# A change to a kernel

A Trainium2 kernel in raw Bass. Each change is traced through the code before it is run; then its result is given, and at the end why.

## The inputs

From the reference program:

~~~python
D_MODEL = 2048
BATCH = 1
SEQ = 256
DEPTH = 2
EXPAND = 2
D_INNER = EXPAND * D_MODEL
PLE_DIM = 256
N_MIXERS = 2
POOL_WINDOWS = (2, 4, 8, 16)
N_POOL_GROUPS = len(POOL_WINDOWS)
POOL_GROUP_DIM = D_INNER // N_POOL_GROUPS
LRU_HEADS = 16
LRU_BLOCK = D_INNER // LRU_HEADS
CONV_WIDTH = 4
LRU_C = 8.0
RMS_EPS = 1e-6
N_POOL_LAYERS = (DEPTH + 1) // 2
N_LRU_LAYERS = DEPTH // 2
MLA_HEADS = 8
MLA_NOPE = 128
MLA_ROPE = 64
MLA_QK = MLA_NOPE + MLA_ROPE
MLA_V = 128
MLA_Q_RANK = 512
MLA_KV_RANK = 512
MLA_WIDTH = MLA_HEADS * MLA_V
ROPE_THETA = 10000.0
Q_BLOCK = 128
SGU_GROUPS = 8
SGU_CHUNK = 128
SGU_WIDTH = 1024
SGU_GROUP_DIM = SGU_WIDTH // SGU_GROUPS
GLA_HEADS = 4
GLA_DK = 128
GLA_DV = 256
GLA_GATE_RANK = 16
GLA_TAU = 16.0
GLA_CHUNK = 128
GLA_WIDTH = GLA_HEADS * GLA_DV
N_BRANCH = 3
BRANCH_WIDTH = 1024
EPS = 1e-6
IN_COLS = sum(IN_SIZES)
IN_SPLITS = tuple(int(c) for c in np.cumsum(IN_SIZES)[:-1])
_drawn_inputs = setup_inputs
def setup_inputs(seed=0):
    out = dict(first_inputs(seed))
    for name, value in second_inputs(seed + 1).items():
        if name != "x":
            out[name + "_2"] = value
    return out
def setup_inputs(seed=0):
    import zlib
    import numpy as np
    out = dict(_drawn_inputs(seed))
    spreads = {}
    factors = {'conv_b': 3.203,
     'lru_ba': 8.0,
     'lru_bx': 8.0,
     'g_ple_in': 3.72,
     'norm_g_2': 8.0,
     'mla_cq_norm_2': 8.0,
     'mla_ckv_norm_2': 8.0,
     'mla_w_uq_2': 3.654,
     'mla_q_norm_2': 8.0,
     'mla_k_norm_2': 8.0,
     'sgu_v_norm_2': 8.0,
     'sgu_b_s_2': 8.0,
     'gla_w_a2_2': 5.455,
     'gla_b_a_2': 8.0,
     'gla_o_norm_2': 8.0}
    for name, (base, spread) in spreads.items():
        noise = np.random.default_rng([zlib.crc32(name.encode()), seed]).standard_normal(out[name].shape)
        drawn = base * np.exp(spread * noise) if base else spread * noise
        out[name] = __import__('jax').numpy.asarray(drawn.astype(out[name].dtype))
    for name, factor in factors.items():
        out[name] = (out[name] * factor).astype(out[name].dtype)
    return out
~~~

## The kernel

This version passes the check below. Parts that the changes do not touch are left out, as marked.

~~~python
from contextlib import ExitStack, contextmanager
import numpy as np
import concourse.bass as bass
from concourse import mybir
P = 128
T = 256
D = 2048
DI = 4096
ND = D // P
NI = DI // P
PLE = 256
NP_ = PLE // P
UNIT_TILES = 8
UNIT = UNIT_TILES * P
# ... lines 15 to 20 stand in the diff
TAPS = 4
HEADS = 16
A_HEADS, NOPE, ROPE, RANK = 8, 128, 64, 512
QK = NOPE + ROPE
G_HEADS, G_DK, G_TAU, LEVELS = 4, 128, 16.0, 8
# ... lines 26 to 29 left out
LRU_C = 8.0
# ... lines 31 to 37 left out
class Stage:
    def __init__(self, name, products, turns, readers):
        self.name, self.products, self.turns, self.readers = name, products, turns, readers
# ... lines 41 to 43 left out
            tile += p.depth
            p.last_unit = (tile - 1) // UNIT_TILES
        assert tile % UNIT_TILES == 0
        self.units = tile // UNIT_TILES
        self.width = len(products)
# ... lines 49 to 54 stand in the diff
    def __init__(self, sem):
        self.sem, self.base, self.step, self.turn, self.per = sem, 0, 0, 0, 0
    def link(self, eng, ins):
        ins.then_inc(self.sem, 1)
        self.step += 1
        eng.wait_ge(self.sem, self.base + self.turn * self.per + self.step)
    @contextmanager
    def loop(self, turn, count, per):
        self.base += self.step
        self.step, self.turn, self.per = 0, turn, per
        yield
        assert self.step == per, (self.step, per)
        self.base += count * per
        self.step, self.turn, self.per = 0, 0, 0
def wait(eng, sem, value):
    if not isinstance(value, int) or value > 0:
        eng.wait_ge(sem, value)
CHANNELS = (
    [(f"g_pre{l}", ND) for l in range(2)] + [(f"g_post{l}", ND) for l in range(2)]
    + [(f"g_ple_in{l}", ND) for l in range(2)] + [(f"g_ple_out{l}", ND) for l in range(2)]
# ... lines 75 to 92 left out
def build(nc, weights, x_in, p_in, channels, inv_counts, tables, positions, w_a2, w_s, b_s, x_scratch,
          out):
    with ExitStack() as ctx:
        def sb(name, shape, dt=F32, into=ctx):
            return into.enter_context(nc.sbuf_tensor(name, shape, dt))
        def sem(name):
            return ctx.enter_context(nc.semaphore(name))
# ... lines 100 to 103 left out
        val = sb("val", [P, 4, T])
# ... lines 105 to 112 left out
        ones_col, eps_col, eps4_col = power[:, 2:3], power[:, 3:4], power[:, 1:2]
        chan = sb("chan", [P, N_CHANNELS])
        lru_act1 = sb("lru_act1", [P, 4, T])
        with ExitStack() as temps:
            taps_in = sb("taps_in", [P, 2, PAD + T], F32, temps)
            p_raw = sb("p_raw", [P, NP_, T], F32, temps)
            lru_act = [sb("lru_act0", [P, 4, T], F32, temps), lru_act1]
            lru_a = sb("lru_a", [P, 2, T], F32, temps)
            decay = sb("decay", [P, NI], F32, temps)
# ... lines 122 to 127 left out
        with ExitStack() as block1:
            inner = sb("inner", [P, NI, 2 * T], F32R, block1)
            wide = sb("wide", [P, NI, T], F32, block1)
# ... lines 131 to 188 left out
        banks = ctx.enter_context(nc.psum_tensor("banks", [P, BANKS, 2 * T], F32))
        ms_bank = ctx.enter_context(nc.psum_tensor("ms_bank", [P, 2 * T], F32))
        pm = ctx.enter_context(nc.psum_tensor("pm", [P, 3, 2 * T], F32))
        raw_in = [sem(f"raw_in{s}") for s in range(SLOTS)]
        hi_done, lo_done, pe_mark = sem("hi_done"), sem("lo_done"), sem("pe_mark")
        dve_read, act_read = sem("dve_read"), sem("act_read")
        act_ready, res_ready = sem("act_ready"), sem("res_ready")
# ... lines 196 to 203 left out
        lru_root, lru_p, lru_at, lru_m, lru_b, lru_y = (
            sem("lru_root"), sem("lru_p"), sem("lru_at"), sem("lru_m"), sem("lru_b"),
# ... lines 206 to 227 left out
        dve_chain, pool_chain = Chain(sem("dve_chain")), Chain(sem("pool_chain"))
        def col(name, m, n=1):
            c = COLUMN[name]
            return chan[:, bass.ds(m + c, n)] if not isinstance(m, int) else chan[:, c + m:c + m + n]
        from_xs = lambda turn, k: xs[:, k, :]
        from_inner = lambda turn, k: inner[:, k, :]
        stages = []
        def stage(name, products, turns, signals, count=None, unroll=False, readers=None):
            s = Stage(name, products, turns, readers or "D" * len(products))
# ... lines 237 to 242 stand in the diff
                stage("window", [Product(ND, from_xs) for _ in range(4)], NI // 4, "p")
                stage("pooled", [Product(8, lambda turn, k: inner[:, turn * 8 + k, :])
                                 for _ in range(8)], NI // 8, "")
                stage("silu", [Product(ND, from_xs) for _ in range(4)], NI // 4, "t q p")
            else:
                stage("conv", [Product(ND, from_xs) for _ in range(4)], NI // 4, "q p")
                lru = []
                for h in range(4):
                    lru += [Product(2, lambda turn, k, h=h: inner[:, turn * 8 + 2 * h + k, :])
                            for _ in range(4)] + [Product(ND, from_xs) for _ in range(2)]
                stage("lru", lru, HEADS // 4, "t q p", count=NI,
                      readers="AAAADD" * 4)
            stage("squared", [Product(NI, from_inner) for _ in range(4)], ND // 4, "p", readers="AAAA")
            stage("plain", [Product(NP_, from_xs) for _ in range(16)], 1, "", readers="A" * 16)
            stage("gate", [Product(ND, from_xs) for _ in range(4)], ND // 4, "t q p")
        for layer in (2, 3):
            four = lambda: [Product(ND, from_xs) for _ in range(4)]
            stage("latent", four(), 2, "t q p", unroll=True)
            stage("rope_k", [Product(ND, from_xs)], 1, "", unroll=True)
            stage("gqk", four(), 2, "")
            stage("gv", four(), 2, "")
            stage("uq", [Product(4, lambda turn, k: latent[:, k, :]) for _ in range(12)], 1, "",
                  unroll=True)
            stage("ukv", [Product(4, lambda turn, k: latent[:, 4 + k, :]) for _ in range(16)], 1, "",
                  unroll=True)
            stage("za", four(), 2, "t q p")
            stage("zc", four(), 2, "t q p")
            stage("vb", four(), 2, "t q p", unroll=True)
            stage("ub", four(), 2, "t q", unroll=True)
            stage("zb", four(), 2, "t q p")
            mix = []
            for _ in range(4):
                for branch in range(3):
                    mix.append(Product(ND, from_xs))
                    mix.append(Product(8, lambda turn, k, b=branch: y_abc[:, 8 * b + k, :]))
            stage("mix", mix, ND // 4, "t q p")
            stages[-1].counts = {"t": 3 * ND, "q": ND, "p": ND}
            stage("wo", [Product(ND, lambda turn, k: merged[:, k, :]) for _ in range(4)], ND // 4, "")
        COUNTED = {"t": act_ready, "q": res_ready, "p": pool_done}
        unit0 = bank0 = mark0 = 0
# ... lines 283 to 288 stand in the diff
            bank0 += s.turns * s.width
            mark0 += s.turns * len(s.marks)
            for e in read0:
                read0[e] += s.turns * s.readers.count(e)
            for c in s.signals.split():
                base[c] += s.counts.get(c, s.count)
# ... lines 295 to 305 left out
        ends = {(s.layer, s.name): s.end for s in stages}
        named = {(s.layer, s.name): s for s in stages}
        block = ctx.enter_context(nc.Block())
        @block.sync
        def _(sp):
            def load(n, slot):
                if isinstance(n, int) and n >= n_units:
# ... lines 313 to 318 left out
            for s in stages:
                def turn(i):
# ... lines 321 to 323 left out
                static = 1 if s is stages[-1] else 0
                if s.turns - static > 1:
                    with sp.Fori(0, s.turns - static) as i:
                        turn(i)
                    if static:
                        turn(s.turns - 1)
# ... lines 330 to 338 stand in the diff
            last = 1 if s is stages[-1] else 0
            n = s.turns - 1 - last
            if n > 0:
                with eng.Fori(1, n + 1) as i:
                    if chain is not None:
                        with chain.loop(i - 1, n, per):
                            turn(i)
                    else:
                        turn(i)
            if last:
                turn(s.turns - 1)
        def used(s, i, u):
            return i * len(s.marks) + (s.mark0 + s.marks_to((u + 1) * UNIT_TILES))
        def used_before(s, i, u):
            if u:
                return used(s, i, u - 1)
            if isinstance(i, int) and i == 0:
# ... lines 356 to 359 left out
            return i * len(s.marks) + (s.mark0 + s.marks_to(p.first_tile + p.depth))
        READ = {"D": dve_read, "A": act_read}
        def read_of(s, i, j):
            e = s.readers[j]
# ... lines 364 to 381 stand in the diff
        def _(pe):
# ... lines 383 to 389 stand in the diff
                    k = 0
                    while k < p.depth:
                        u, c = divmod(p.first_tile + k, UNIT_TILES)
                        n = min(p.depth - k, UNIT_TILES - c)
# ... lines 394 to 397 left out
                        for t in range(n):
# ... lines 399 to 402 left out
                            nc.tensor.matmul(bank, w_hi[:, slot, w], x[:, 0:T], start=(k + t == 0), stop=False)
                            nc.tensor.matmul(bank, w_hi[:, slot, w], x[:, T:2 * T], start=False, stop=False)
                        if c == 0:
                            pe.wait_ge(lo_done, unit)
                        for t in range(n):
                            w = slice((c + t) * P, (c + t + 1) * P)
                            ins = nc.tensor.matmul(bank, w_lo[:, slot, w], p.operand(i, k + t)[:, 0:T],
# ... lines 410 to 485 left out
            def attention_start(c):
                pe.wait_ge(att_rsq, c + 1)
                pe.wait_ge(gla_normed, (c + 1) * G_HEADS)
                for r in range(4):
                    pe.wait_ge(att_qsq, 4 * c + r + 1)
                    half = r % 2
                    for tb in range(2):
# ... lines 493 to 498 left out
                        for h in range(4):
                            ins = nc.tensor.matmul(pm[:, 2, at + h:at + h + 1], q_sq[:, h, tok],
                                                   ones_col, start=False,
# ... lines 502 to 517 left out
            def attention_scores(c, h):
# ... lines 519 to 525 left out
                for tb in range(2):
                    keys = slice(0, (tb + 1) * P)
                    o_ = pm[:, 0, 0:P] if tb == 0 else pm[:, 0, P:3 * P]
# ... lines 529 to 585 left out
            for n, s in enumerate(stages):
                l = s.layer
                ready = hook = None
                if s.name in ("window", "conv", "latent"):
                    ready = lambda k, f=feeds: pe.wait_ge(xs_ready, f * ND + k + 1)
                    hook = lambda f=feeds: mean_square_x(l, "enter", f)
                    feeds += 1
                elif s.name == "gate":
                    ready = lambda k, f=feeds: pe.wait_ge(xs_ready, f * ND + k + 1)
                    hook = lambda f=feeds: mean_square_x(l, "ple", f)
                    feeds += 1
                elif s.name == "squared":
                    ready = lambda k, b=stages[n - 1].base["p"]: pe.wait_ge(pool_done, b + k + 1)
                elif s.name == "plain":
                    ready = lambda k: pe.wait_ge(p_ready, l * NP_ + k + 1)
                elif s.name == "wo":
                    ready = lambda k, b=stages[n - 1].base["p"]: pe.wait_ge(pool_done, b + k + 1)
                if s.name in ("lru", "mix"):
                    pe.wait_ge(pool_done, s.base["p"])
                if s.name in ("uq", "ukv"):
                    pe.wait_ge(res_ready, ends[l, "latent"]["q"])
                def turn(i):
                    if s.name == "pooled":
# ... lines 609 to 615 stand in the diff
                if s.name == "rope_k":
                    pe.wait_ge(pool_done, s.base["p"])
                    mean_square(l, "cq", [acc[:, :]])
                    mean_square(l, "ckv", [acc_kv[:, :]])
                if s.name == "gqk":
# ... lines 621 to 631 left out
        def _(sc):
            def split_hi(n, slot, free):
                if isinstance(n, int) and n >= n_units:
# ... lines 635 to 637 left out
                nc.scalar.activation(w_hi[:, slot, :], raw[:, slot, :], ACT.Copy).then_inc(hi_done, 1)
            def feed(f, gain, first):
                for b in range(4):
# ... lines 641 to 644 left out
                    elif f == 5:
                        sc.wait_ge(*read_of(named[2, "wo"], b, 3))
                    else:
                        sc.wait_ge(x_updated, (f - 1) * 4 + b + 1)
                    for k in range(4 * b, 4 * b + 4):
                        nc.scalar.activation(xs[:, k, 0:T], x_buf[:, k, :], ACT.Copy,
                                             scale=col(gain, k)).then_inc(x_hi, 1)
# ... lines 652 to 664 left out
            def read_turned(c, use, dest, scale=None):
                for r in range(4):
# ... lines 667 to 671 left out
                    else:
                        ins = nc.scalar.activation(d, pm[:, r % 2, :], ACT.Copy,
                                                   scale=scale[:, r // 2:r // 2 + 1])
                    ins.then_inc(turn_read, 1)
            def gla_forget(c):
# ... lines 677 to 679 left out
                nc.scalar.activation(g_e, g_e, ACT.Ln, bias=ones_col).then_inc(gla_exp, 1)
            def gla(c):
                read_turned(c, 0, g_v)
                def decay(n):
# ... lines 684 to 687 left out
                    nc.scalar.activation(d, d, ACT.Exp, scale=-1.0).then_inc(gla_decay, 1)
# ... lines 689 to 698 left out
            def attention(c):
# ... lines 700 to 707 left out
                for r in range(2):
                    sc.wait_ge(att_spread, 2 * c + r + 1)
                    for b in range(2):
                        at = 4 * r + 2 * b
                        nc.scalar.activation(k_rstd[:, at:at + 2, :].rearrange("p a b -> p (a b)"),
                                             pm[:, b, :], ACT.Copy, scale=float(D)).then_inc(att_krstd, 1)
                def copy_out(h):
                    sc.wait_ge(att_o, c * A_HEADS + h + 1)
                    nc.scalar.activation(q_buf[:, h, :], pm[:, 2, 0:T], ACT.Copy).then_inc(att_done, 1)
                for h in range(A_HEADS + 2):
                    g = c * A_HEADS + h
                    if h < A_HEADS:
                        sc.wait_ge(att_max, g + 1)
                        for tb in range(2):
                            span = slice(0, P) if tb == 0 else slice(P, 3 * P)
                            nc.scalar.activation(probs[h % 2][:, span], att_s[h % 2][:, span], ACT.Exp,
                                                 scale=q_scale[:, tb * 8 + h:tb * 8 + h + 1],
# ... lines 725 to 729 left out
                    if 1 <= h <= A_HEADS:
                        sc.wait_ge(att_turned, g)
                        nc.scalar.activation(probs_t, pm[:, 1, 0:3 * P], ACT.Copy).then_inc(att_pt, 1)
# ... lines 733 to 740 left out
            nc.scalar.activation(tiny[:, 1, :], col("lru_L", 0, NI), ACT.Abs).then_inc(decay_e, 1)
            sc.wait_ge(decay_e, 1)
            nc.scalar.activation(tiny[:, 0, :], tiny[:, 1, :], ACT.Exp, scale=-1.0).then_inc(decay_e, 1)
            feeds = gelus = 0
            for n, s in enumerate(stages):
# ... lines 746 to 753 left out
                if s.name == "squared":
                    sc.wait_ge(res_ready, s.base["q"])
# ... lines 756 to 759 left out
                    nc.scalar.activation(xs[:, 0:NP_, 0:T], p_raw[:], ACT.Copy).then_inc(p_hi, 1)
# ... lines 761 to 776 left out
                if s.name == "vb":
                    sc.wait_ge(res_ready, s.base["q"])
                    sc.dma_start(w_st, w_s[l - 2]).then_inc(sgu_in, 16)
                    sc.dma_start(b_st, b_s[l - 2]).then_inc(sgu_in, 16)
                def head(i, h):
                    m = i * 8 + 2 * h
                    t = i * 4 + h
                    for j in range(4):
# ... lines 785 to 792 stand in the diff
                            .then_inc(act_read, 1)
# ... lines 794 to 808 stand in the diff
                        split_hi(i * s.units + n_, n_ % SLOTS, used_before(s, i, u))
                        if s.name == "lru":
                            h, q = divmod(u, 5)
                            if q == 0:
                                head(i, h)
                            elif q == 1:
                                if not (isinstance(i, int) and i == h == 0):
# ... lines 816 to 821 left out
                        for j, p in enumerate(s.products):
                            if p.last_unit != u:
                                continue
                            if s.name in ("squared", "plain"):
# ... lines 826 to 833 stand in the diff
                                root(l, "ple" if s.name == "gate" else "enter")
                            m = i * s.width + j
                            if s.name == "latent":
                                sc.wait_ge(*read_of(s, i, j))
                                nc.scalar.activation(latent[:, m, 0:T], val[:, j % 4, :], ACT.Copy,
                                                     scale=col(("cq_g%d" if m < 4 else "ckv_g%d")
# ... lines 840 to 842 left out
                            if s.name == "mix" and j % 2 == 0:
                                slot = (j // 2) % 2
                                sc.wait_ge(*read_of(s, i, j))
                                nc.scalar.activation(act[:, slot, :], val[:, 2 * slot, :], ACT.Tanh,
                                                     scale=0.5).then_inc(act_ready, 1)
                            if s.name in ("silu", "gate", "za", "zc", "zb"):
                                sc.wait_ge(*read_of(s, i, j))
                                wait(sc, pool_done, m + (s.base["p"] - 3))
                                nc.scalar.activation(act[:, j % 4, :], val[:, j % 4, :], ACT.Tanh,
                                                     scale=0.5).then_inc(act_ready, 1)
                def tanh_z(i, h, j):
                    z = i * 8 + 2 * h + j
                    sc.wait_ge(*read_of(s, i, 6 * h + 4 + j))
# ... lines 856 to 858 left out
                def gelu_tanh(m):
                    sc.wait_ge(inner_ready, gelus * 8 + m + 1)
                    a = act[:, m % 4, :]
                    nc.scalar.activation(a, a, ACT.Tanh, scale=GELU_A).then_inc(act_ready, 1)
# ... lines 863 to 879 left out
            sc.wait_ge(*read_end(stages[-1]))
# ... lines 881 to 883 left out
        def _(ve):
            link = lambda ins: dve_chain.link(ve, ins)
            def split_lo(n, slot):
                if isinstance(n, int) and n >= n_units:
                    return
                ve.wait_ge(hi_done, n + 1)
                nc.vector.tensor_tensor(w_lo[:, slot, :], raw[:, slot, :], w_hi[:, slot, :].bitcast(F32),
# ... lines 891 to 897 stand in the diff
                nc.vector.reciprocal(dest[:, 0:T], rms[:]).then_inc(rstd_ready, 1)
                ve.wait_ge(rstd_ready, q + 1)
            def feed(f, gain, residual):
                if residual is not None:
                    source, res_gain, l, which = residual
                    norm(l, which, rstd_r)
                def lows(b):
                    for k in range(4 * b, 4 * b + 4):
                        ve.wait_ge(x_hi, f * ND + k + 1)
                        nc.vector.scalar_tensor_tensor(
                            out=xs[:, k, T:2 * T], in0=x_buf[:, k, :], scalar=col(gain, k),
                            in1=xs[:, k, 0:T].bitcast(F32), op0=ALU.mult, op1=ALU.subtract)\
                            .then_inc(xs_ready, 1)
                for b in range(4):
                    if residual is not None:
                        r4 = source[:, 4 * b:4 * b + 4, :]
                        link(nc.vector.tensor_tensor(
                            r4, r4, rstd_r[:, None, :].broadcast_to([P, 4, T]), ALU.mult))
# ... lines 916 to 959 left out
            def gla(c):
# ... lines 961 to 973 left out
                def difference(n):
                    h, half = divmod(n, 2)
                    b_ = b_cum[:, h, :]
# ... lines 977 to 1034 left out
            def attention(c):
# ... lines 1036 to 1066 left out
                def softmax_start(h):
                    g, s_, slot = c * A_HEADS + h, att_s[h % 2], h % 2
# ... lines 1069 to 1097 left out
            def spatial_gate(c):
# ... lines 1099 to 1104 left out
                for g in range(S_GROUPS):
                    ve.wait_ge(sgu_mix, c * S_GROUPS + g + 1)
                    nc.vector.scalar_tensor_tensor(
# ... lines 1108 to 1110 left out
                        op0=ALU.mult, op1=ALU.add).then_inc(sgu_read, 1)
# ... lines 1112 to 1122 left out
            nc.vector.tensor_scalar(half_b[:, 0, :], col("lru_ba", 0, NI), 0.5, None, ALU.mult)
            nc.vector.tensor_scalar(half_b[:, 1, :], col("lru_bx", 0, NI), 0.5, None, ALU.mult)\
                .then_inc(consts_ready, 1)
            for n in range(LOOKAHEAD):
                split_lo(n, n % SLOTS)
            ve.wait_ge(decay_e, 2)
            e, s2, s_, t_ = (tiny[:, j, :] for j in range(4))
            link(nc.vector.tensor_scalar(t_, e, 2.0, None, ALU.add))
# ... lines 1131 to 1138 stand in the diff
                l = s.layer
                if s.name == "za":
                    ve.wait_ge(att_done, (l - 1) * A_HEADS)
                if n:
                    wait(ve, pool_done, s.base["p"])
                if s.name in ("window", "conv"):
                    feed(feeds, f"g_pre{l}", (gated, "g_ple_out0", 0, "gate") if l else None)
                    feeds += 1
                if s.name == "conv":
# ... lines 1148 to 1163 left out
                def first(i, j):
# ... lines 1165 to 1173 left out
                    elif s.name == "pooled":
                        nc.vector.tensor_scalar(wide[:, m, :], product(s, i, j), col("pool_b", m),
                                                col("pool_scale", m), ALU.add, ALU.mult)\
                            .then_inc(dve_read, 1)
                    elif s.name in ("silu", "gate", "za", "zc", "zb", "vb", "ub", "latent"):
# ... lines 1179 to 1183 left out
                    elif s.name in ("rope_k", "gqk", "gv", "uq", "ukv"):
# ... lines 1185 to 1189 left out
                        r_ = {"uq": rstd_r, "ukv": rstd_kv}.get(s.name, rstd_x)
                        nc.vector.tensor_tensor(dest, source, r_[:], ALU.mult).then_inc(dve_read, 1)
                    elif s.name == "mix":
                        pair, q = i * (s.width // 2) + j // 2, j // 2
                        v, a = val[:, 2 * (q % 2) + j % 2, :], act[:, q % 2, :]
                        if j % 2 == 0:
                            nc.vector.tensor_tensor(v, product(s, i, j), rstd_x[:], ALU.mult)\
                                .then_inc(dve_read, 1)
                            return
                        m, branch = i * 4 + q // 3, q % 3
                        sum_ = act[:, 2 + (q // 3) % 2, :]
                        ve.wait_ge(act_ready, pair + (s.base["t"] + 1))
                        if branch == 0:
                            wait(ve, pool_done, m + (s.base["p"] - 1))
                        nc.vector.scalar_tensor_tensor(
                            out=v if branch else sum_, in0=a, scalar=1.0, in1=product(s, i, j),
                            op0=ALU.add, op1=ALU.mult).then_inc(dve_read, 1)
                        if branch:
                            ve.wait_ge(*read_of(s, i, j))
                            ins = nc.vector.tensor_tensor(sum_, sum_, v, ALU.add)
                        if branch == 2:
                            ins.then_inc(res_ready, 1)
                    elif s.name == "wo":
                        nc.vector.scalar_tensor_tensor(
                            out=x_buf[:, m, :], in0=product(s, i, j), scalar=0.5, in1=x_buf[:, m, :],
                            op0=ALU.mult, op1=ALU.add).then_inc(dve_read, 1)
                    elif s.name == "conv":
# ... lines 1217 to 1219 left out
                        ve.wait_ge(*read_of(s, i, j))
                        o_ = wide[:, m, :]
# ... lines 1222 to 1230 left out
                        ins.then_inc(res_ready, 1)
                def second(i, j):
# ... lines 1233 to 1240 left out
                    elif s.name == "latent":
                        ve.wait_ge(act_ready, m + (s.base["t"] + 1))
                        nc.vector.scalar_tensor_tensor(
# ... lines 1244 to 1246 left out
                            .then_inc(res_ready, 1)
                    elif s.name in ("silu", "za", "zc", "zb"):
# ... lines 1249 to 1252 left out
                        nc.vector.scalar_tensor_tensor(out=a, in0=a, scalar=0.5, in1=y[:, m, :],
                                                       op0=ALU.mult, op1=ALU.mult).then_inc(res_ready, 1)
                    elif s.name == "gate":
                        ve.wait_ge(act_ready, m + (s.base["t"] + 1))
                        nc.vector.scalar_tensor_tensor(
                            out=gated[:, m, :], in0=a, scalar=1.0, in1=gated[:, m, :],
                            op0=ALU.add, op1=ALU.mult).then_inc(res_ready, 1)
                def gelu(m):
                    v, a = val[:, m % 4, :], act[:, m % 4, :]
                    ve.wait_ge(act_ready, m + (s.base["t"] + 1))
                    if s.name == "vb":
                        ins = nc.vector.scalar_tensor_tensor(out=s_v[:, m, :], in0=a, scalar=1.0, in1=v,
                                                             op0=ALU.add, op1=ALU.mult)
                    else:
                        link(nc.vector.scalar_tensor_tensor(out=a, in0=a, scalar=1.0, in1=v,
                                                            op0=ALU.add, op1=ALU.mult))
                        ins = nc.vector.scalar_tensor_tensor(
                            out=s_mix[:, m, :], in0=a, scalar=0.5, in1=s_mix[:, m, :], op0=ALU.mult,
                            op1=ALU.mult)
# ... lines 1272 to 1291 stand in the diff
                    t, m = i * 4 + h, i * 8 + 2 * h
                    ve.wait_ge(lru_b, t + 1)
                    for j in range(2):
                        ins = nc.vector.tensor_tensor_scan(
                            out=wide[:, m + j, :], data0=lru_a[:, j, :], data1=lru_act[h % 2][:, j, :],
                            initial=0.0, op0=ALU.mult, op1=ALU.add)
# ... lines 1298 to 1302 left out
                        .then_inc(dve_read, 1)
                def finish_z(i, h, j):
                    z = i * 8 + 2 * h + j
                    ve.wait_ge(act_ready, z + (s.base["t"] + 1))
# ... lines 1307 to 1314 stand in the diff
                    if q == 0:
                        if last:
                            scan(*last)
                    elif q == 1:
# ... lines 1319 to 1328 left out
                def turn(i):
                    for u in range(s.units):
                        n_ = s.unit0 + u + LOOKAHEAD
                        split_lo(i * s.units + n_, n_ % SLOTS)
                        if s.name == "lru":
                            lru_unit(i, u)
                            continue
                        for j, p in enumerate(s.products):
                            if p.last_unit == u:
                                first(i, j)
                                if s.name in ("vb", "ub"):
                                    if i * s.width + j >= 2:
# ... lines 1341 to 1347 stand in the diff
                    finish_z(s.turns - 1, 3, 0)
                    finish_z(s.turns - 1, 3, 1)
                elif s.name in ("window", "silu", "gate", "latent", "za", "zc", "zb"):
                    second(s.turns - 1, s.width - 1)
# ... lines 1352 to 1367 left out
        def _(gp):
            link = lambda ins: pool_chain.link(gp, ins)
            def feed(f):
                for b in range(4):
                    gp.wait_ge(x_sq, f * 4 + b + 1)
# ... lines 1373 to 1377 left out
                    gp.wait_ge(sq_added, f * 4 + b + 1)
# ... lines 1379 to 1382 left out
            gp.wait_ge(consts_ready, 1)
            gp.wait_ge(consts_in, 32)
            feeds = 0
            for n, s in enumerate(stages):
                l = s.layer
                if s.name in ("window", "conv"):
# ... lines 1389 to 1393 left out
                if s.name == "latent":
                    feed(feeds)
                    feeds += 1
                    if l == 2:
                        gp.wait_ge(rope_done, 2)
                    link(nc.gpsimd.memset(acc_kv[:], 0.0))
                if s.name in ("squared", "gate", "latent", "vb"):
                    before_ = {"squared": "out", "gate": "gate", "latent": "cq"}
                    if s.name == "vb":
                        gp.wait_ge(ms_ready, norms[l, "cq"] + 1)
                    else:
                        wait(gp, ms_ready, norms[l, before_[s.name]])
                    wait(gp, sgu_ms, l - 2)
                    link(nc.gpsimd.memset(acc[:], 0.0))
                def post(i, j, group=None):
                    m = i * (4 if s.name == "mix" else s.width) + j
                    wait(gp, pool_done, m + s.base["p"])
                    if s.name == "window":
                        x_ = win[:, j % 4, :]
                        gp.wait_ge(*read_of(s, i, j))
                        wait(gp, tile_split, m - 3)
                        src = x_
                        for level in range(group + 1):
                            dst = win[:, 4 + level % 2, :]
                            back = PAD - (1 << level)
                            link(nc.gpsimd.tensor_tensor(dst[:, PAD:], src[:, PAD:],
                                                         src[:, back:back + T], ALU.add))
# ... lines 1421 to 1425 left out
                    elif s.name in ("silu", "za", "zc", "zb"):
                        gp.wait_ge(res_ready, m + (s.base["q"] + 1))
                        first_tile = {"za": 0, "zb": 8, "zc": 16}.get(s.name)
                        split(inner[:, m, :] if s.name == "silu" else y_abc[:, m + first_tile, :],
                              act[:, j % 4, :])
                    elif s.name == "mix":
                        gp.wait_ge(res_ready, m + (s.base["q"] + 1))
                        split(merged[:, m, :], act[:, 2 + j % 2, :])
                    elif s.name == "latent":
                        gp.wait_ge(*read_of(s, i, j))
                        a, sum_ = val[:, j % 4, :], (acc if m < 4 else acc_kv)[:]
                        link(nc.gpsimd.tensor_tensor(sq[:], a, a, ALU.mult))
                        nc.gpsimd.tensor_tensor(sum_, sum_, sq[:], ALU.add).then_inc(pool_done, 1)
                        gp.wait_ge(pool_done, m + (s.base["p"] + 1))
                    elif s.name == "conv":
                        gp.wait_ge(res_ready, m + (s.base["q"] + 1))
                        split(inner[:, m, :], wide[:, m, :])
                    elif s.name in ("squared", "gate"):
                        if s.name == "squared":
                            gp.wait_ge(*read_of(s, i, j))
                            a = o_buf[:, m, :]
                        else:
                            gp.wait_ge(res_ready, m + (s.base["q"] + 1))
                            a = gated[:, m, :]
                        link(nc.gpsimd.tensor_tensor(sq[:], a, a, ALU.mult))
                        nc.gpsimd.tensor_tensor(acc[:], acc[:], sq[:], ALU.add).then_inc(pool_done, 1)
                        gp.wait_ge(pool_done, m + (s.base["p"] + 1))
                def turn(i):
# ... lines 1454 to 1465 stand in the diff
                                gp.wait_ge(res_ready, z + (s.base["q"] + 1))
                                split(inner[:, z, :], act[:, j, :])
                    elif s.name in ("vb", "ub"):
                        for j in range(s.width):
                            gelu_inner(i * s.width + j)
                            if s.name == "vb" and i * s.width + j >= 2:
                                square_v(i * s.width + j - 2)
                    else:
                        for j in range(4 if s.name == "mix" else s.width):
                            post(i, j)
                def gelu_inner(m):
                    v, a = val[:, m % 4, :], act[:, m % 4, :]
                    gp.wait_ge(*read_of(s, m // 4, m % 4))
                    wait(gp, res_ready, m + (s.base["q"] - 3))
                    link(nc.gpsimd.tensor_tensor(a, v, v, ALU.mult))
                    link(nc.gpsimd.tensor_scalar(a, a, GELU_C, 1.0, ALU.mult, ALU.add))
                    nc.gpsimd.tensor_tensor(a, a, v, ALU.mult).then_inc(inner_ready, 1)
                def square_v(m):
                    gp.wait_ge(res_ready, m + (s.base["q"] + 1))
                    wait(gp, pool_done, m + s.base["p"])
                    link(nc.gpsimd.tensor_tensor(sq[:], s_v[:, m, :], s_v[:, m, :], ALU.mult))
                    nc.gpsimd.tensor_tensor(acc[:], acc[:], sq[:], ALU.add).then_inc(pool_done, 1)
                if s.name == "window":
                    for group in range(4):
# ... lines 1490 to 1493 left out
                            group_turn(0)
                            group_turn(1)
                        else:
                            with gp.Fori(2 * group, 2 * group + 2) as i:
# ... lines 1498 to 1504 stand in the diff
                    gp.wait_ge(sgu_var, l - 1)
                    nc.gpsimd.tensor_tensor(s_rstd, s_col, power[:, 0:1].broadcast_to([P, 2]), ALU.pow)\
                        .then_inc(sgu_rstd, 1)
                if s.name == "ukv":
                    gp.wait_ge(att_roped, l - 1)
                    for h in range(A_HEADS):
                        g, grp = (l - 2) * A_HEADS + h, h // 4
                        if h >= 2:
                            gp.wait_ge(att_scores, g - 1)
# ... lines 1514 to 1516 left out
                if s.name == "gv":
                    for n in range(2 * G_HEADS):
                        gp.wait_ge(gla_q, (l - 2) * 2 * G_HEADS + n + 1)
                        d = g_d[n % 2]
                        nc.gpsimd.tensor_tensor(
                            d, d, gqk[:, 4 + n // 2:5 + n // 2, :].broadcast_to([P, 4, T]), ALU.mult)\
# ... lines 1523 to 1588 left out
        parts += [tiles(w[:, part[n]]) for n in ("za", "zc", "vb", "ub", "zb")]
# ... lines 1590 to 1643 left out
~~~

## The check

Each version is built for the chip and then run in the instruction-level simulator with its race detector on. The run must end, and the outputs must be finite and agree with the reference within bounds. A version can fail by a data race, a semaphore race, a deadlock, NaN or inf, wrong values, a read of memory that it has not written, or a refusal by the build. The simulator fills memory that was never written with NaN and refuses most reads of bytes that still belong to an earlier tile.

## Change 1, to the kernel above

~~~diff
--- before.py
+++ after.py
@@ -15,6 +15,7 @@
 SLOTS = 4
 LOOKAHEAD = SLOTS - 1
 BANKS = 4
+LRU_BANKS = 6
 EPS = 1e-6
 POOL_WINDOWS = (2, 4, 8, 16)
 PAD = 16
@@ -49,6 +50,9 @@
         ends = {p.first_tile + p.depth for p in products}
         ends |= {(u + 1) * UNIT_TILES for u in range(self.units)}
         self.marks = sorted(ends)
+        self.n_banks = BANKS
+    def bank(self, j):
+        return (self.bank0 + j) % self.n_banks
     def marks_to(self, tile):
         return sum(m <= tile for m in self.marks)
 class Chain:
@@ -237,6 +241,7 @@
             s.layer, s.unroll = layer, unroll
             s.counts = {}
             s.signals, s.count = signals, count or turns * len(products)
+            s.n_banks = LRU_BANKS if name == "lru" else BANKS
             stages.append(s)
         for layer in range(2):
             if layer == 0:
@@ -283,6 +288,7 @@
         read0 = {"D": 0, "A": 0}
         base = dict.fromkeys(COUNTED, 0)
         for s in stages:
+            bank0 = 0 if s.name == "lru" else bank0
             s.unit0, s.bank0, s.base = unit0, bank0, dict(base)
             s.mark0, s.read0 = mark0, dict(read0)
             unit0 += s.turns * s.units
@@ -330,9 +336,9 @@
                 else:
                     for i in range(s.turns):
                         turn(i)
-        def run_stage(eng, s, turn, per=None, chain=None):
+        def run_stage(eng, s, turn, per=None, chain=None, unroll=False):
             turn(0)
-            if s.unroll:
+            if s.unroll or unroll:
                 for i in range(1, s.turns):
                     turn(i)
                 return
@@ -364,18 +370,26 @@
             return READ[e], i * s.readers.count(e) + (s.read0[e] + s.readers[:j + 1].count(e))
         def read_end(s):
             return read_of(s, s.turns - 1, s.width - 1)
+        def product_bank(s, j):
+            b = s.bank(j)
+            return banks[:, b, 0:T] if b < BANKS else pm[:, b - BANKS, 0:T]
         def occupant(s, i, j):
-            n = stages.index(s)
-            j -= BANKS
-            while j < 0:
-                if isinstance(i, int) and i == 0:
+            if not isinstance(i, int):
+                j -= s.n_banks
+                return (s, i, j) if j >= 0 else (s, i - 1, j + s.width)
+            n, b = stages.index(s), s.bank(j)
+            while True:
+                j -= 1
+                if j < 0:
+                    i, j = i - 1, s.width - 1
+                if i < 0:
                     n -= 1
-                    if n < 0:
+                    if n < 0 or (b >= BANKS and stages[n].n_banks <= b):
                         return None
                     s = stages[n]
-                    i = s.turns
-                i, j = i - 1, j + s.width
-            return s, i, j
+                    i, j = s.turns - 1, s.width - 1
+                if s.bank(j) == b:
+                    return s, i, j
         def before(s, i, j):
             return (i, j - 1) if j else (i - 1, s.width - 1)
         @block.tensor
@@ -383,7 +397,7 @@
             def products(s, i, ready=None, after_first=None):
                 tile = 0
                 for j, p in enumerate(s.products):
-                    bank = banks[:, (s.bank0 + j) % BANKS, 0:T]
+                    bank = product_bank(s, j)
                     held = occupant(s, i, j)
                     if held is not None:
                         pe.wait_ge(*read_of(*held))
@@ -609,7 +623,7 @@
                         pe.wait_ge(tile_split, i * 8 + 8)
                     static = isinstance(i, int) and i == 0
                     products(s, i, ready if static else None, hook if static else None)
-                run_stage(pe, s, turn)
+                run_stage(pe, s, turn, unroll=s.name == "mix")
                 if s.name in ("plain", "gate"):
                     pe.wait_ge(pool_done, s.end["p"])
                     mean_square(l, "out" if s.name == "plain" else "gate", [acc[:, :]])
@@ -785,8 +799,7 @@
                         sc.wait_ge(pe_mark, product_end(s, i, 6 * h + j))
                         if j == 0:
                             wait(sc, lru_y, t - 1)
-                        nc.scalar.activation(lru_act[h % 2][:, j, :], banks[:, (s.bank0 + 6 * h + j) % BANKS, 0:T],
-                                             ACT.Tanh, scale=0.5,
+                        nc.scalar.activation(lru_act[h % 2][:, j, :], product_bank(s, 6 * h + j), ACT.Tanh, scale=0.5,
                                              bias=half_b[:, j // 2, bass.ds(m + j % 2, 1)]
                                              if not isinstance(m, int) else
                                              half_b[:, j // 2, m + j % 2:m + j % 2 + 1])\
@@ -794,15 +807,15 @@
                 def head_decay(i, h):
                     t = i * 4 + h
                     sc.wait_ge(lru_p, t + 1)
-                    nc.scalar.activation(lru_a[:, :, :], val[:, 0:2, :], ACT.Exp, scale=-1.0)\
-                        .then_inc(lru_at, 1)
+                    nc.scalar.activation(lru_a[:, :, :], val[:, 0:2, :], ACT.Exp, scale=-1.0)
+                    nc.scalar.activation(val[:, 2:4, :], val[:, 0:2, :], ACT.Exp, scale=-2.0)
                     nc.scalar.activation(lru_act[h % 2][:, 0:2, :], val[:, 0:2, :], ACT.Tanh)\
                         .then_inc(lru_at, 1)
                 def head_root(i, h):
                     t = i * 4 + h
                     sc.wait_ge(lru_m, t + 1)
                     m_ = lru_act[h % 2][:, 0:2, :]
-                    nc.scalar.activation(m_, m_, ACT.Sqrt).then_inc(lru_root, 1)
+                    nc.scalar.activation(m_, m_, ACT.Sqrt, scale=1.0 / 16).then_inc(lru_root, 1)
                 def turn(i):
                     for u in range(s.units):
                         n_ = s.unit0 + u + LOOKAHEAD
@@ -826,8 +839,7 @@
                                 o_ = o_buf if s.name == "squared" else gated
                                 sc.wait_ge(pe_mark, product_end(s, i, j))
                                 m = i * s.width + j
-                                nc.scalar.activation(o_[:, m, :], banks[:, (s.bank0 + j) % BANKS, 0:T],
-                                                     ACT.Copy).then_inc(act_read, 1)
+                                nc.scalar.activation(o_[:, m, :], product_bank(s, j), ACT.Copy).then_inc(act_read, 1)
                                 continue
                             if (s.name in ("window", "conv", "latent", "gate")
                                     and isinstance(i, int) and i == j == 0):
@@ -891,7 +903,7 @@
                                         ALU.subtract).then_inc(lo_done, 1)
             def product(s, i, j):
                 ve.wait_ge(pe_mark, product_end(s, i, j))
-                return banks[:, (s.bank0 + j) % BANKS, 0:T]
+                return product_bank(s, j)
             def norm(l, which, dest):
                 q = norms[l, which]
                 ve.wait_ge(root_ready, q + 1)
@@ -1131,8 +1143,8 @@
             link(nc.vector.reciprocal(t_, t_))
             link(nc.vector.tensor_tensor(s_, e, t_, ALU.mult))
             log1p_over_2(s_, s2, t_)
-            link(nc.vector.tensor_scalar(s_, col("lru_L", 0, NI), -LRU_C, 0.0, ALU.mult, ALU.max))
-            link(nc.vector.scalar_tensor_tensor(out=decay[:], in0=t_, scalar=2 * LRU_C, in1=s_,
+            link(nc.vector.tensor_scalar(s_, col("lru_L", 0, NI), -LRU_C / 2, 0.0, ALU.mult, ALU.max))
+            link(nc.vector.scalar_tensor_tensor(out=decay[:], in0=t_, scalar=LRU_C, in1=s_,
                                                 op0=ALU.mult, op1=ALU.add))
             feeds = gelus = 0
             for n, s in enumerate(stages):
@@ -1272,20 +1284,18 @@
                     ins.then_inc(res_ready, 1)
                 def gates(i, h):
                     t, m = i * 4 + h, i * 8 + 2 * h
-                    sig = lru_act[h % 2][:, :, :]
-                    ve.wait_ge(*read_of(s, i, 6 * h + 3))
-                    link(nc.vector.tensor_scalar(sig, sig, 0.5, 0.5, ALU.mult, ALU.add))
+                    ve.wait_ge(*read_of(s, i, 6 * h + 1))
                     for j in range(2):
                         d = decay[:, bass.ds(m + j, 1)] if not isinstance(m, int) else \
                             decay[:, m + j:m + j + 1]
-                        ins = nc.vector.tensor_scalar(val[:, j, :], sig[:, j, :], d, None, ALU.mult)
+                        ins = nc.vector.tensor_scalar(val[:, j, :], lru_act[h % 2][:, j, :], 1.0, d,
+                                                      ALU.add, ALU.mult)
                     ins.then_inc(lru_p, 1)
                 def one_minus_a2(i, h):
                     t = i * 4 + h
-                    ve.wait_ge(lru_at, t * 2 + 2)
-                    link(nc.vector.tensor_tensor(val[:, 0:2, :], lru_a[:, :, :], lru_a[:, :, :], ALU.mult))
+                    ve.wait_ge(lru_at, t + 1)
                     m_ = lru_act[h % 2][:, 0:2, :]
-                    nc.vector.scalar_tensor_tensor(out=m_, in0=val[:, 0:2, :], scalar=1.0, in1=m_,
+                    nc.vector.scalar_tensor_tensor(out=m_, in0=val[:, 2:4, :], scalar=1.0, in1=m_,
                                                    op0=ALU.add, op1=ALU.mult)\
                         .then_inc(lru_m, 1)
                 def scan(i, h):
@@ -1307,8 +1317,7 @@
                     a, v = act[:, j, :], act[:, 2 + j, :]
                     link(nc.vector.scalar_tensor_tensor(out=a, in0=a, scalar=1.0, in1=v,
                                                         op0=ALU.add, op1=ALU.mult))
-                    nc.vector.scalar_tensor_tensor(out=a, in0=a, scalar=0.5, in1=wide[:, z, :],
-                                                   op0=ALU.mult, op1=ALU.mult).then_inc(res_ready, 1)
+                    nc.vector.tensor_tensor(a, a, wide[:, z, :], ALU.mult).then_inc(res_ready, 1)
                 def lru_unit(i, u):
                     h, q = divmod(u, 5)
                     last = None if isinstance(i, int) and i == h == 0 else (i, h - 1) if h else (i - 1, 3)
@@ -1341,7 +1350,7 @@
                                         gelu(i * s.width + j - 2)
                                 elif not (isinstance(i, int) and i == 0 and j == 0):
                                     second(*before(s, i, j))
-                per = {"window": 4, "silu": 4, "conv": 12, "lru": 16, "za": 4, "zc": 4, "zb": 4}.get(s.name, 0)
+                per = {"window": 4, "silu": 4, "conv": 12, "lru": 8, "za": 4, "zc": 4, "zb": 4}.get(s.name, 0)
                 run_stage(ve, s, turn, per, dve_chain)
                 if s.name == "lru":
                     scan(s.turns - 1, 3)
@@ -1454,12 +1463,15 @@
                     if s.name == "lru":
                         for h in range(4):
                             t, m = i * 4 + h, i * 8 + 2 * h
+                            u_ = wide[:, bass.ds(m, 2), :] if not isinstance(m, int) else wide[:, m:m + 2, :]
+                            gate_ = lru_act[h % 2][:, 2:4, :]
+                            gp.wait_ge(*read_of(s, i, 6 * h + 3))
+                            link(nc.gpsimd.tensor_tensor(gate_, gate_, ones_col[:, None, :].broadcast_to([P, 2, T]),
+                                                         ALU.add))
+                            link(nc.gpsimd.tensor_tensor(gate_, gate_, u_, ALU.mult))
+                            b_ = lru_act[h % 2][:, 0:2, :]
                             gp.wait_ge(lru_root, t + 1)
-                            b_ = lru_act[h % 2][:, 0:2, :]
-                            link(nc.gpsimd.tensor_tensor(b_, b_, lru_act[h % 2][:, 2:4, :], ALU.mult))
-                            nc.gpsimd.tensor_tensor(b_, b_, wide[:, bass.ds(m, 2), :]
-                                                    if not isinstance(m, int) else wide[:, m:m + 2, :],
-                                                    ALU.mult).then_inc(lru_b, 1)
+                            nc.gpsimd.tensor_tensor(b_, b_, gate_, ALU.mult).then_inc(lru_b, 1)
                             for j in range(2):
                                 z = m + j
                                 wait(gp, pool_done, z + s.base["p"])
@@ -1498,7 +1510,7 @@
                                 with pool_chain.loop(i - 2 * group, 2, 4 * (group + 2)):
                                     group_turn(i)
                 elif s.name not in ("pooled", "plain", "rope_k", "gqk", "gv", "uq", "ukv", "wo"):
-                    run_stage(gp, s, turn, 12 if s.name == "lru" else 4, pool_chain)
+                    run_stage(gp, s, turn, 16 if s.name == "lru" else 4, pool_chain)
                 if s.name == "vb":
                     square_v(6)
                     square_v(7)
~~~

### Trace

1. Hunks in order.
 - `LRU_BANKS = 6`; `Stage.n_banks` and `Stage.bank(j)`: bank rotation per stage.
 - `s.n_banks`: 6 for "lru", 4 otherwise. `bank0` becomes 0 at "lru".
 - `run_stage` gains `unroll`; PE passes it for "mix".
 - `product_bank`: banks 4 and 5 are `pm[:, 0]` and `pm[:, 1]`. `occupant` is rewritten as a backward search. PE writes, and ACT and DVE read, through `product_bank`.
 - `head_decay`: a new Exp with scale -2 into `val[:, 2:4]`; one `lru_at` increment instead of two. `head_root`: Sqrt with scale 1/16.
 - `decay` halved; `gates` and `one_minus_a2` shortened; `finish_z` loses the 0.5.
 - DVE `per` goes 16 to 8. Pool makes the input gate and the product with u itself, `per` 12 to 16.

2. Bank arithmetic. Before "lru", product counts are window 32, pooled 32, silu 32, squared 16, plain 16, gate 16, conv 32: all multiples of 4, so the reset to 0 keeps the rotation in phase. "lru" has width 24, and 24 % 6 = 0, so a product keeps its bank on every turn. After 4 turns `bank0` is 96, and 96 % 4 = 0. PSUM is `banks` 4, `ms_bank` 1 and `pm` 3, eight in all. Nothing grows.

3. Does `occupant` name the right previous holder?
 - "lru" i=0, j=0: b=0; the search enters conv i=7 and stops at j=0, which has bank 0.
 - j=4: b=4; it runs through j=3..0, reaches conv, and `stages[n].n_banks <= b` is 4 <= 4, so None.
 - j=6: it finds j=0. Symbolic i, first trip 1, j=0: (s, 0, 18), and 18 % 6 = 0. Last trip i=3, j=23: (s, 3, 17), bank 5 both times.
 - "squared" i=0, j=0..3: it finds "lru" i=3, j=18..21, banks 0..3, readers A; the wait is on `act_read`.
 - For a 4-bank stage of width 4 or 24, the symbolic form is the old j-4. `rope_k` of width 1 only shifts later `bank0`, and static turns search by bank.
 The map is consistent.

4. Is `pm` free when "lru" takes it, and released afterwards? The printed uses of `pm` are attention and turned reads, in layers 2 and 3; the mean squares have `ms_bank`, though the body of `mean_square` is left out. Banks 4 and 5 hold only products with j % 6 in {4, 5}, readers `"DD"`. PE in "squared" waits `pool_done` up to `b + k + 1` for k to 31; each count rests on `finish_z` and so on the DVE read of z. The later attention matmuls follow on PE. That orders the release. Each product starts with `start=(k + t == 0)`, which clears its own 2 KiB bank only, so pm bank 2 is untouched.

5. Could PE now deadlock? Product 6(h+1)+4 needs the DVE read of 6h+4. Formerly product 6(h+1)+2 needed that same read, earlier. Products 6(h+1)+0..3 need ACT reads of 6h+0..3, which the old order already demanded. Every new wait is weaker than the old chain, so no cycle is added. Unrolling "mix" on PE only changes i to integers; the wait values are the same numbers and 36 units per turn keep slots in phase.

6. Values. Old p was (0.5 tanh + 0.5)·d. New: `1.0, d, ALU.add, ALU.mult` gives (tanh + 1)·d', with d' halved by `-LRU_C / 2` and `scalar=LRU_C`. Equal. `val[:, 2:4]` = exp(-2p) = a², and (a² + 1)·tanh(p) = 1 - a². Sqrt(m/16) = sqrt(m)/4. Pool's gate is tanh + 1 = 2·sigmoid, so b is (1/4)·2 = 1/2 of the old b. The scan has `initial=0.0` and is linear, so `wide` holds y/2. `finish_z` formerly multiplied (tanh + 1)·v·0.5·y; now (tanh + 1)·v·(y/2). The halvings balance.

7. `lru_at` with one increment: does DVE know that the second Exp has landed? The three activations are consecutive on ACT, and the increment sits on the Tanh, last. The Trainium skill states that ScalarE's queue is strict FIFO and that an increment attached to an engine instruction fires on completion. `one_minus_a2` waits `t + 1`: 1 for head 0, 16 for head 15, matching one increment per head. This covers `val[:, 2:4]` and `lru_a`.

8. Who else uses `val[:, 2:4]` during "lru"? `finish_z` names `act[:, j, :], act[:, 2 + j, :]`, not `val`. Conv uses end before the first lru matmul because PE does `pe.wait_ge(pool_done, s.base["p"])`. On the next head ACT overwrites after `lru_p` t+2, from `gates(t+1)`, which follows `one_minus_a2(t)` on DVE. `gates(t+1)` overwrites `val[:, 0:2]` after DVE has waited on `lru_at` t+1, after all three ACT reads. `lru_a` is overwritten after `lru_p`, and `scan(*last)` at q == 0 precedes the next gates on DVE. All close.

9. `gates` now waits only for `6 * h + 1`. It reads `lru_act[h % 2][:, j, :]` for j=0,1, the products with that count. Planes 2 and 3 go to Pool, which waits `6 * h + 3`: for i=0, h=0, read0 + 4. No DVE line shown still touches those planes; the scan's `data1` is planes 0 and 1. ACT's refill for head t+2 waits `lru_y` at t+1, i.e. scan t done, hence `lru_b` t and Pool's reads done.

10. Removed links on DVE: did they protect anything else? `finish_z` reads `wide` written by the scan on the same engine, and the skill warns that such a read needs a semaphore. Its first operation is still linked; that wait passes after an instruction later than the scan in the FIFO queue has completed. `gates` and `one_minus_a2` read only other engines' results. Closed.

11. Chain counts. DVE: `finish_z` has one link, twice per head, four heads: 8. Pool: two links on `gate_`, and the old 12 was 4·(1 + 2), so each split has one link; now 4·(2 + 2) = 16. Both asserts hold.

12. Pool operands: all SBUF, no PSUM. `ones_col[:, None, :].broadcast_to([P, 2, T])` follows the shape of printed Pool broadcasts; `power` is a constant, and Pool waits `consts_ready` and `consts_in` first, though its filling line is left out. `u_` is conv output for which Pool waited `res_ready`; the scan overwrites it only after `lru_b`. The mid-step write and read of `gate_` are separated by `link`.

13. Weighing: the riskiest new access is ACT's write of `val[:, 2:4]` with no increment of its own; the Tanh's `.then_inc(lru_at, 1)` and the wait `t + 1` close it. Next is PSUM in `pm`, closed by the `pool_done` waits of "squared". No fault stands on the printed lines; the forecast is a pass, with residual doubt in the unseen fill of `power` and unseen uses of `pm`.

Verdict before the run: it passes the check (chance of passing: 85 in 100).

### Result

The version passed the check. It also gave the right result on a Trainium2 chip.

## Why change 1 passed

A near version was refused by the build:

~~~text
ValueError: I-31401: Engine Pool is invalid for TensorScalarPtr instruction. Must be DVE. A scalar_tensor_tensor runs only on the Vector engine (DVE), and the compiler refuses the program. Use nc.vector.scalar_tensor_tensor
  line 1377, in build: @block.gpsimd
  line 1513, in _: run_stage(gp, s, turn, 12 if s.name == "lru" else 4, pool_chain)
  line 341, in run_stage: turn(0)
  line 1470, in turn: link(nc.gpsimd.scalar_tensor_tensor(out=gate_, in0=gate_, scalar=1.0, in1=u_,
~~~

From that version to this one (the hunks that bear on the fault; 7 others are left out):

~~~diff
--- before.py
+++ after.py
@@ -1468,6 +1467,7 @@
                             gate_ = lru_act[h % 2][:, 2:4, :]
                             gp.wait_ge(*read_of(s, i, 6 * h + 3))
-                            link(nc.gpsimd.scalar_tensor_tensor(out=gate_, in0=gate_, scalar=1.0, in1=u_,
-                                                                op0=ALU.add, op1=ALU.mult))
+                            link(nc.gpsimd.tensor_tensor(gate_, gate_, ones_col[:, None, :].broadcast_to([P, 2, T]),
+                                                         ALU.add))
+                            link(nc.gpsimd.tensor_tensor(gate_, gate_, u_, ALU.mult))
                             b_ = lru_act[h % 2][:, 0:2, :]
                             gp.wait_ge(lru_root, t + 1)
@@ -1511,5 +1511,5 @@
                                     group_turn(i)
                 elif s.name not in ("pooled", "plain", "rope_k", "gqk", "gv", "uq", "ukv", "wo"):
-                    run_stage(gp, s, turn, 12 if s.name == "lru" else 4, pool_chain)
+                    run_stage(gp, s, turn, 16 if s.name == "lru" else 4, pool_chain)
                 if s.name == "vb":
                     square_v(6)
~~~

The place most likely to break is Pool's new input-gate work, because the step "add one, then multiply by u" fits a single `scalar_tensor_tensor`, which Pool does not have. The near version wrote `nc.gpsimd.scalar_tensor_tensor(out=gate_, in0=gate_, scalar=1.0, in1=u_, ...)`. The build refused it: "Engine Pool is invalid for TensorScalarPtr instruction. Must be DVE." That rule comes from the message.

This version uses two linked instructions: `nc.gpsimd.tensor_tensor(gate_, gate_, ones_col[:, None, :].broadcast_to([P, 2, T]), ALU.add)`, then `nc.gpsimd.tensor_tensor(gate_, gate_, u_, ALU.mult)`. Pool already runs `tensor_tensor` elsewhere, and all three operands are in SBUF. `link` waits for the add before the multiply reads `gate_`.

The split adds one link per head. The near version had one gate link and two split links, so 4 × 3 = 12. Now it is 4 × 4 = 16, and `16 if s.name == "lru"` agrees, so `assert self.step == per` holds. Had 12 stayed with the new lines, that assert would stop the build (not run).

The trace in hindsight. The forecast was right. Steps 11 and 12 decided it for the near version's lines: the count 4·(2 + 2) = 16, and the link between the write and the read of `gate_`. Step 12 checked where the operands lie but not whether Pool has the instruction, which is the rule the near version broke.

One sentence of step 10 is false: `gates` does not read only other engines' results, since it also reads `decay`, which the Vector engine itself writes. That write is inside a `link` before the stages begin, so the step's conclusion stands.

Step 4 rests on left-out bodies for other uses of `pm`, step 8 on part of conv's code, steps 8 and 9 on unprinted parts of `lru_unit` and `scan`, and step 12 on the unseen fill of `power`. Step 7 takes completion order from a strict FIFO queue, an inference. The simulator pass settles the doubts about `power` and `pm` for the checker; the chip gave the right result too.

To carry over. When arithmetic moves from the Vector engine to Pool, check that Pool accepts each instruction, not only that its operands are in SBUF. If one fused instruction becomes two linked ones, recount the chain's links per loop trip against `per`.
